# A change to a kernel

A Trainium2 kernel in Tile. Each change is traced through the code before it is run; then its result is given, and at the end why.

## The inputs

From the reference program:

~~~python
D_MODEL = 1024
BATCH = 1
SEQ = 256
DEPTH = 2
N_HEADS_MLA = 8
MLA_QK_NOPE = 64
MLA_QK_ROPE = 32
MLA_V = 64
MLA_Q_RANK = 768
MLA_KV_RANK = 256
MLA_QK = MLA_QK_NOPE + MLA_QK_ROPE
N_HEADS_SB = 8
SB_HEAD = 64
N_HEADS_MOBA = 8
MOBA_HEAD = 64
MOBA_BLOCK = 256
MOBA_TOPK = 3
MOBA_Q_CHUNK = 32
Q_BLOCK = 128
ROPE_THETA = 500000.0
PARTIAL_ROPE_DIM = MOBA_HEAD // 4
D_FF = 4 * D_MODEL
N_BRANCH = 3
EPS = 1e-6
NEG_INF = -1e30
W_MLA = N_HEADS_MLA * MLA_V
W_SB = N_HEADS_SB * SB_HEAD
W_MOBA = N_HEADS_MOBA * MOBA_HEAD
IN_SPLITS = (MLA_Q_RANK, MLA_KV_RANK, MLA_QK_ROPE, 3 * W_SB, 3 * W_MOBA, N_BRANCH * D_MODEL)
D_IN = sum(IN_SPLITS)
SPLIT_POINTS = [int(v) for v in np.cumsum(IN_SPLITS)[:-1]]
kernel_name = "hybrid_mla_stickbreak_moba_adaln"
_drawn_inputs = setup_inputs
def setup_inputs(seed: int = 0) -> dict:
    key = jax.random.key(seed)
    ks = jax.random.split(key, 24)
    f32 = jnp.float32
    def nrm(k, shape, fan_in):
        return jax.random.normal(k, shape, f32) * (fan_in ** -0.5)
    def gain(k, shape):
        return 1.0 + 0.02 * jax.random.normal(k, shape, f32)
    L = DEPTH
    return {
        "x": jax.random.normal(ks[0], (BATCH, SEQ, D_MODEL), f32),
        "c": jax.random.normal(ks[1], (BATCH, D_MODEL), f32),
        "positions": jnp.broadcast_to(jnp.arange(SEQ, dtype=jnp.int32)[None, :], (BATCH, SEQ)),
        "w_ada": nrm(ks[2], (L, D_MODEL, 6 * D_MODEL), D_MODEL),
        "b_ada": 0.02 * jax.random.normal(ks[3], (L, 6 * D_MODEL), f32),
        "norm1_g": gain(ks[4], (L, D_MODEL)),
        "norm2_g": gain(ks[5], (L, D_MODEL)),
        "w_in": nrm(ks[6], (L, D_MODEL, D_IN), D_MODEL),
        "q_norm_g": gain(ks[7], (L, MLA_Q_RANK)),
        "w_uq": nrm(ks[8], (L, MLA_Q_RANK, N_HEADS_MLA * MLA_QK), MLA_Q_RANK),
        "kv_norm_g": gain(ks[9], (L, MLA_KV_RANK)),
        "w_ukv": nrm(ks[10], (L, MLA_KV_RANK, N_HEADS_MLA * (MLA_QK_NOPE + MLA_V)), MLA_KV_RANK),
        "w_o_mla": nrm(ks[11], (L, W_MLA, D_MODEL), W_MLA),
        "w_o_sb": nrm(ks[12], (L, W_SB, D_MODEL), W_SB),
        "w_o_moba": nrm(ks[13], (L, W_MOBA, D_MODEL), W_MOBA),
        "w_out": nrm(ks[14], (L, D_MODEL, D_MODEL), D_MODEL),
        "w_ff1": nrm(ks[15], (L, D_MODEL, D_FF), D_MODEL),
        "w_ff2": nrm(ks[16], (L, D_FF, D_MODEL), D_FF),
        "final_norm_g": gain(ks[17], (D_MODEL,)),
    }
def setup_inputs(seed=0):
    import zlib
    import numpy as np
    out = dict(_drawn_inputs(seed))
    spreads = {}
    factors = {'norm1_g': 5.169, 'norm2_g': 2.8, 'q_norm_g': 8.0, 'kv_norm_g': 8.0, 'final_norm_g': 2.905}
    for name, (base, spread) in spreads.items():
        noise = np.random.default_rng([zlib.crc32(name.encode()), seed]).standard_normal(out[name].shape)
        drawn = base * np.exp(spread * noise) if base else spread * noise
        out[name] = __import__('jax').numpy.asarray(drawn.astype(out[name].dtype))
    for name, factor in factors.items():
        out[name] = (out[name] * factor).astype(out[name].dtype)
    return out
~~~

## The kernel

This version passes the check below.

~~~python
import math
from contextlib import ExitStack
import ml_dtypes
import numpy as np
import concourse.bass as bass
import concourse.tile as tile
from concourse import mybir
from concourse._compat import with_exitstack
F32 = mybir.dt.float32
F32R = mybir.dt.float32r
BF = mybir.dt.bfloat16
I32 = mybir.dt.int32
AF = mybir.ActivationFunctionType
OP = mybir.AluOpType
AX = mybir.AxisListType
L = 2
D = 1024
S = 256
KT = D // 128
EPS = 1e-6
NEG = -1e30
TWO_PI = 2.0 * math.pi
PI_SAFE = 3.1415925
MAGIC = 12582912.0
WS, WB, AHEAD = 3, 3, 2
SW = 4, 4
POOL_SPLIT = 1, 3, 5
WARM = 8, 4, 24
@with_exitstack
def trunk(ctx, tc, xT, cT, pos, inv, signs, masks, vecs, gfin, wada, win, wkpe, wuq, wukv, wo, wout, wff1, wff2, out):
    nc = tc.nc
    cpool = ctx.enter_context(tc.tile_pool(name="const", bufs=1))
    wpool = ctx.enter_context(tc.tile_pool(name="w", bufs=1))
    big = ctx.enter_context(tc.tile_pool(name="big", bufs=1))
    work = ctx.enter_context(tc.tile_pool(name="work", bufs=1))
    psum = ctx.enter_context(tc.tile_pool(name="psum", bufs=1, space=bass.MemoryType.PSUM))
    def mmps(name):
        return psum.tile([128, 2, 256], F32, name=name, tag="mm", bufs=3)
    def atps(name):
        return psum.tile([128, 2, 512], F32, name=name, tag="at", bufs=2)
    def msps(name):
        return psum.tile([128, 512], F32, name=name, tag="ms", bufs=1)
    def slot(name, dt=F32, shape=(128, 8, 256)):
        return big.tile(list(shape), dt, name=name, tag="slot", bufs=8)
    def t512(name, dt=F32):
        return work.tile([128, 2, 256], dt, name=name, tag="t512", bufs=4)
    def t768(name, dt=F32):
        return work.tile([128, 2, 384], dt, name=name, tag="t768", bufs=4)
    def t256(name):
        return work.tile([128, 256], F32, name=name, tag="t256", bufs=5)
    invs = cpool.tile([128, 2], F32, name="invs")
    x = cpool.tile([128, KT, S], F32, name="x")
    ct = cpool.tile([128, KT], F32, name="ct")
    cb = cpool.tile([128, D], F32, name="cb")
    vec = cpool.tile([128, L, 72], F32, name="vec")
    gf = cpool.tile([128, KT], F32, name="gf")
    posi = work.tile([128, S], I32, name="posi", tag="t256", bufs=5)
    msk = cpool.tile([128, 3, 128], BF, name="msk")
    ident_b, mask_sm, mask_sb = (msk[:, i, :] for i in range(3))
    csr = cpool.tile([128, 3, 128], F32R, name="csr")
    upper, rot_m, rot_b = (csr[:, i, :] for i in range(3))
    neg_ones = cpool.tile([128, 128], F32R, name="negs")
    ident = cpool.tile([128, 128], F32, name="ident")
    minus = neg_ones.bitcast(F32)
    nc.sync.dma_start(ct, cT)
    nc.sync.dma_start(ident, signs[:, 3, :])
    def bc(ap):
        return ap[:, None, :].to_broadcast([128, 2, ap.shape[-1]])
    tab = cpool.tile([128, 4, S], F32, name="tab")
    cosm, cosb, sinm, sinb = (tab[:, i, :] for i in range(4))
    def table_angles():
        posf = t256("posf")
        nc.vector.tensor_copy(posf, posi)
        c1 = 6.28125
        c2 = np.array([TWO_PI - c1], np.float32).view(np.uint32)
        c2 = float((c2 & np.uint32(0xFFFFF000)).view(np.float32)[0])
        c3 = TWO_PI - c1 - c2
        ang, n = t512("ang"), t512("turns")
        for i in range(2):
            nc.vector.tensor_scalar(ang[:, i, :], posf, invs[:, i:i + 1], None, op0=OP.mult)
        nc.vector.tensor_scalar(n, ang, 1.0 / TWO_PI, MAGIC, op0=OP.mult, op1=OP.add)
        nc.vector.tensor_scalar(n, n, MAGIC, None, op0=OP.subtract)
        return ang, n, (c1, c2, c3)
    def tables(ang, n, cs):
        for f in cs:
            nc.vector.scalar_tensor_tensor(ang, n, -f, ang, op0=OP.mult, op1=OP.add)
        nc.vector.tensor_scalar(ang, ang, PI_SAFE, -PI_SAFE, op0=OP.min, op1=OP.max)
        nc.scalar.activation(tab[:, 0:2, :], ang, AF.Abs)
        nc.scalar.activation(tab[:, 2:4, :], ang, AF.Sin)
        nc.scalar.activation(tab[:, 0:2, :], tab[:, 0:2, :], AF.Sin, scale=-1.0, bias=quarter)
        nc.scalar.preload_act_table_set(joint)
    eps = cpool.tile([128, 1], F32, name="eps")
    nc.vector.memset(eps, EPS)
    quarter = cpool.tile([128, 1], F32, name="quarter")
    nc.vector.memset(quarter, math.pi / 2)
    joint = "natural_log_exp_and_others"
    tc.keep_in_program_order(nc.scalar.preload_act_table_set(joint))
    def sigmoid(dst, src, tmp):
        nc.scalar.activation(tmp, src, AF.Abs)
        nc.scalar.activation(tmp, tmp, AF.Exp, scale=-1.0)
        nc.scalar.activation(tmp, tmp, AF.Ln, bias=1.0)
        nc.vector.scalar_tensor_tensor(tmp, src, 0.0, tmp, op0=OP.min, op1=OP.subtract)
        nc.scalar.activation(dst, tmp, AF.Exp)
    tc.no_sync_barrier()
    class Job:
        def __init__(self, src, f, parts, raw=False):
            self.src, self.f, self.parts, self.raw = src, f, parts, raw
    jobs = []
    side = []
    state = {"dma": 0, "split": 0}
    PIECES = 4
    def fetch(i):
        job = jobs[i]
        job.ws = wpool.tile([128, 2048], F32, name="ws", tag="ws", bufs=WS)
        o = 0
        for src in (job.src if isinstance(job.src, list) else [job.src]):
            n = src.shape[-1]
            nc.sync.dma_start(job.ws[:, o:o + n], src)
            o += n
            yield
    def fetch_to(i):
        while state["dma"] <= min(i, len(jobs) - 1):
            for _ in fetch(state["dma"]):
                pass
            state["dma"] += 1
    def split_piece():
        i, pc = divmod(state["split"], PIECES)
        if i >= len(jobs):
            return
        job = jobs[i]
        if job.raw:
            state["split"] += PIECES
            return
        if pc == 0:
            job.wh = wpool.tile([128, 2048], F32R, name="wh", tag="wh", bufs=WB)
            job.wl = wpool.tile([128, 2048], F32R, name="wl", tag="wl", bufs=WB)
        n = job.f // PIECES
        a = slice(pc * n, pc * n + n)
        nc.scalar.activation(job.wh[:, a], job.ws[:, a], AF.Copy)
        eng = nc.gpsimd if i in POOL_SPLIT else nc.vector
        eng.tensor_sub(job.wl[:, a], job.ws[:, a], job.wh[:, a].bitcast(F32))
        state["split"] += 1
    def split_to(i, pc):
        while state["split"] < min(PIECES * i + pc, PIECES * len(jobs)):
            split_piece()
    def pump():
        for g in list(side[:2]):
            if g[1] > 0:
                g[1] -= 1
                continue
            try:
                g[1] = next(g[0])
            except StopIteration:
                side.remove(g)
    def drain():
        while side:
            pump()
    def spawn(g):
        side.append([g, 0])
    def run(i):
        job = jobs[i]
        fetch_to(i + WS - 1)
        n = len(job.parts)
        split_to(i, PIECES)
        for j, part in enumerate(job.parts):
            split_to(i + AHEAD, PIECES * j // n + 1)
            part(*((job.ws,) if job.raw else (job.wh, job.wl)))
            split_to(i + AHEAD, PIECES * (j + 1) // n)
            pump()
    def split(dh, dl, src):
        nc.scalar.activation(dh, src, AF.Copy)
        nc.vector.tensor_sub(dl, src, dh.bitcast(F32))
    mods = [cpool.tile([128, 48], F32, name=f"mod{l}") for l in range(L)]
    def ada(l, b, ws):
        for i in range(2):
            w = ws[:, i * D:i * D + D]
            nc.vector.scalar_tensor_tensor(w, w, 1.0, cb, op0=OP.mult, op1=OP.mult,
                                           accum_out=mods[l][:, 2 * b + i:2 * b + i + 1])
        s = slice(2 * b, 2 * b + 2)
        nc.vector.tensor_add(mods[l][:, s], mods[l][:, s], vec[:, l, s])
    def ada_jobs(l, chunk):
        for b in (2 * chunk, 2 * chunk + 1):
            pending.append(Job(wada[l, b], 2048, [lambda ws, b=b: ada(l, b, ws)], raw=True))
    pending = []
    every = {"n": 0, "k": 2}
    def add_job(job):
        jobs.append(job)
        every["n"] += 1
        if pending and every["n"] % every["k"] == 0:
            jobs.append(pending.pop(0))
    def flush():
        while pending:
            jobs.append(pending.pop(0))
    def col(l, sec, kt):
        return mods[l][:, sec * 8 + kt:sec * 8 + kt + 1]
    class Rms:
        def __init__(self, n):
            self.n, self.i, self.acc, self.late = n, 0, None, []
        def square(self, a, b, keep=False):
            sq = t512("sq")
            nc.scalar.activation(sq[:, 0, :], a, AF.Square)
            nc.scalar.activation(sq[:, 1, :], b, AF.Square)
            if keep:
                self.late += [sq[:, 0, :], sq[:, 1, :]]
            elif self.i == 0:
                self.acc = work.tile([128, S], F32, name="sacc", tag="rr", bufs=2)
                nc.vector.tensor_add(self.acc, sq[:, 0, :], sq[:, 1, :])
            else:
                nc.vector.tensor_add(sq[:, 0, :], sq[:, 0, :], sq[:, 1, :])
                nc.vector.tensor_add(self.acc, self.acc, sq[:, 0, :])
            self.i += 1
        def square_late(self, a):
            sq = t256("sql")
            nc.scalar.activation(sq, a, AF.Square)
            self.late.append(sq)
        def sum(self):
            self.ps = mmps("ssum")[:, 0, :]
            terms = ([self.acc] if self.acc is not None else []) + self.late
            for i, t in enumerate(terms):
                nc.tensor.matmul(self.ps, minus, t, start=i == 0, stop=i == len(terms) - 1)
        def root(self):
            v, y, y2, z = (t256(n) for n in ("v", "y", "y2", "yh"))
            nc.scalar.activation(y, self.ps, AF.Ln, scale=-1.0 / self.n, bias=eps)
            nc.scalar.activation(v, self.ps, AF.Identity, scale=-1.0 / self.n, bias=eps)
            nc.scalar.activation(y, y, AF.Exp, scale=-0.5)
            nc.scalar.activation(y2, y, AF.Square)
            nc.scalar.activation(z, y, AF.Copy, scale=-0.5)
            nc.vector.tensor_mul(v, v, y2)
            r = work.tile([128, S], F32, name="rr", tag="rr", bufs=2)
            nc.vector.scalar_tensor_tensor(r, v, -3.0, z, op0=OP.add, op1=OP.mult)
            return r
    hh = cpool.tile([128, KT, S], F32R, name="hh")
    hl = cpool.tile([128, KT, S], F32R, name="hl")
    def x_pair(u):
        return x[:, 2 * u, :], x[:, 2 * u + 1, :]
    def gain(l, gofs, sc, ks=(0, KT), gs=None):
        if gs is None:
            gs = cpool.tile([128, KT], F32, name=f"gs{l}{sc}")
        a, b = ks
        nc.vector.scalar_tensor_tensor(gs[:, a:b], mods[l][:, sc * 8 + a:sc * 8 + b], 1.0,
                                       vec[:, l, gofs + a:gofs + b], op0=OP.add, op1=OP.mult)
        return gs
    def modulate(l, r, gs, sh, ks=range(KT)):
        ts = {}
        for k in list(ks) + [None]:
            if k is not None:
                ts[k] = t256("ht")
                nc.vector.scalar_tensor_tensor(ts[k], x[:, k, :], gs[:, k:k + 1], r, op0=OP.mult, op1=OP.mult)
                nc.scalar.activation(hh[:, k, :], ts[k], AF.Identity, bias=col(l, sh, k))
            if k is None or k > ks[0]:
                b = ks[-1] if k is None else k - 1
                nc.vector.scalar_tensor_tensor(hl[:, b, :], ts[b], col(l, sh, b), hh[:, b, :].bitcast(F32),
                                               op0=OP.add, op1=OP.subtract)
    def mm3(o, wh, wl, ah, al, first, last):
        nc.tensor.matmul(o, wh, ah, start=first, stop=False)
        nc.tensor.matmul(o, wh, al, start=False, stop=False)
        nc.tensor.matmul(o, wl, ah, start=False, stop=last)
    def half(ps, i, wh, wl, kts, ncol, c, ah, al):
        for k in range(kts):
            c0 = k * ncol + c
            mm3(ps[:, i, :], wh[:, c0:c0 + 128], wl[:, c0:c0 + 128], ah[:, k, :], al[:, k, :],
                k == 0, k == kts - 1)
    def job(src, f, kts, act, done, ncol=256, before=None, outer=False):
        cell = {}
        def part(j, i):
            def go(wh, wl):
                if i == 0:
                    if j == 0 and before:
                        before()
                    cell["ps"] = mmps("ps")
                ah, al = act()
                half(cell["ps"], i, wh, wl, kts, ncol, j * 256 + i * 128, ah, al)
                if i == 1:
                    done(cell["ps"], j)
            return go
        def both(wh, wl):
            ps = mmps("ps")
            ah, al = act()
            for k in range(kts):
                for i in range(2):
                    c = k * ncol + i * 128
                    for n, (w, a) in enumerate(((wh, ah), (wh, al), (wl, ah))):
                        nc.tensor.matmul(ps[:, i, :], w[:, c:c + 128], a[:, k, :],
                                         start=i == 0 and k == 0 and n == 0, stop=k == kts - 1 and n == 2,
                                         skip_group_check=True)
            done(ps, 0)
        if outer:
            add_job(Job(src, f, [both]))
            return
        add_job(Job(src, f, [part(j, i) for j in range(min(ncol, 512) // 256) for i in range(2)]))
    def v_job(src, cell, u, done=None):
        st = {}
        def part(t):
            def go(wh, wl):
                if t == 0:
                    if u == 0:
                        cell["v"] = work.tile([128, 2, 512], F32, name="v", tag="v", bufs=2)
                    st["ps"] = mmps("vps")
                ps = st["ps"]
                for k in range(KT):
                    s = slice(k * 256, k * 256 + 256)
                    mm3(ps[:, t, :], hh[:, k, t * 128:t * 128 + 128], hl[:, k, t * 128:t * 128 + 128],
                        wh[:, s], wl[:, s], k == 0, k == KT - 1)
                if t == 1:
                    nc.scalar.activation(cell["v"][:, :, u * 256:u * 256 + 256], ps, AF.Copy)
                    if done:
                        done()
            return go
        add_job(Job(src, 2048, [part(0), part(1)]))
    def v_part(ps, t, wh, wl, o, ks):
        for k in ks:
            s = slice(o, o + 256)
            o += 256
            for n, (a, w) in enumerate(((hh, wh), (hh, wl), (hl, wh))):
                nc.tensor.matmul(ps[:, t, :], a[:, k, t * 128:t * 128 + 128], w[:, s],
                                 start=t == 0 and k == 0 and n == 0,
                                 stop=k == KT - 1 and n == 2, skip_group_check=True)
    def first_jobs(qk_done, sbv, start):
        banks = {}
        def bank(u):
            if u not in banks:
                if u < 4:
                    t = atps("first")
                    for n in range(2):
                        banks[u + n] = t[:, n, :].rearrange("p (a b) -> p a b", b=256)
                else:
                    banks[u] = mmps("first")
            return banks[u]
        def part(u, i, o, q):
            def go(wh, wl):
                ps = bank(u)
                ks = range(2 * q, 2 * q + 2)
                if u < 4:
                    for k in ks:
                        c = o + (k - 2 * q) * 256 + i * 128
                        for n, (w, a) in enumerate(((wh, hh), (wh, hl), (wl, hh))):
                            nc.tensor.matmul(ps[:, i, :], w[:, c:c + 128], a[:, k, :],
                                             start=i == 0 and k == 0 and n == 0,
                                             stop=k == KT - 1 and n == 2, skip_group_check=True)
                    if q == 3 and i:
                        qk_done(u)(ps, 0)
                else:
                    v_part(ps, i, wh, wl, o, ks)
                    if q == 3 and i:
                        if u == 4:
                            sbv["v"] = work.tile([128, 2, 512], F32, name="v", tag="v", bufs=2)
                        nc.scalar.activation(sbv["v"][:, :, (u - 4) * 256:(u - 3) * 256], ps, AF.Copy)
                        if u == 5:
                            start()
            return go
        for q in range(4):
            for us in (range(4), range(4, 6)):
                jobs.append(Job([win[0, u][:, q * 512:q * 512 + 512] for u in us], 512 * len(us),
                                [part(u, i, 512 * (u - us[0]), q) for u in us for i in range(2)]))
    def av(pT, v, p, oh, ol):
        po = mmps("po")
        for h in range(2):
            d = slice(64 * h, 64 * h + 64)
            vc = slice(p * 128 + 64 * h, p * 128 + 64 * h + 64)
            nc.tensor.matmul(po[d, 0, :], v[:, 0, vc], pT[:, h, 0:256], start=True, stop=False,
                             tile_position=(0, 64 * h))
        for h in range(2):
            d = slice(64 * h, 64 * h + 64)
            vc = slice(p * 128 + 64 * h, p * 128 + 64 * h + 64)
            nc.tensor.matmul(po[d, 0, 128:256], v[:, 1, vc], pT[:, h, 256:384], start=False, stop=True,
                             tile_position=(0, 64 * h))
        split(oh[:, p, :], ol[:, p, :], po[:, 0, :])
    def masked(ps, cols, mask, stop):
        nc.tensor.matmul(ps[:, cols], ident_b, mask, start=False, stop=stop, skip_group_check=True)
    def sb_attn(qk, v, p, out):
        z = atps("z")
        for s in range(2):
            for h in range(2):
                d = slice(64 * h, 64 * h + 64)
                q, k = qk[d, 2 * p, :], qk[d, 2 * p + 1, :]
                if s == 0:
                    nc.tensor.matmul(z[:, h, 0:256], k[:, 0:128], q, start=True, stop=False, skip_group_check=True)
                else:
                    nc.tensor.matmul(z[:, h, 256:384], k[:, 128:256], q[:, 128:256], start=False, stop=False,
                                     skip_group_check=True)
        for h in range(2):
            for c in (0, 256):
                masked(z[:, h, :], slice(c, c + 128), mask_sb, True)
        l = t768("l")
        zv = z[:, :, 0:384]
        nc.scalar.activation(l, zv, AF.Abs)
        nc.scalar.activation(l, l, AF.Exp, scale=-1.0)
        nc.scalar.activation(l, l, AF.Ln, bias=1.0)
        nc.vector.scalar_tensor_tensor(l, zv, 0.0, l, op0=OP.max, op1=OP.add)
        lh, ll = t768("lh", F32R), t768("ll", F32R)
        split(lh, ll, l)
        yield 1
        for h in range(2):
            for o, n, w, c in ((0, 256, upper, 0), (128, 128, neg_ones, 256), (256, 128, upper, 256)):
                for t in (lh, ll):
                    nc.tensor.matmul(z[:, h, o:o + n], w, t[:, h, c:c + n], start=False, stop=t is ll,
                                     skip_group_check=True)
        a = t768("a")
        nc.scalar.activation(a, zv, AF.Exp)
        yield 0
        av(a, v, p, *out)
    def sm_attn(qs, ks, v, p, o, scale):
        s = atps("s")
        for h in range(2):
            nc.tensor.matmul(s[:, h, 0:128], qs[h][:, 0:128], ks[h][:, 0:128], start=True, stop=False,
                             skip_group_check=True)
        for h in range(2):
            nc.tensor.matmul(s[:, h, 128:384], qs[h][:, 128:256], ks[h], start=False, stop=False,
                             skip_group_check=True)
        for h in range(2):
            for c in (0, 256):
                masked(s[:, h, :], slice(c, c + 128), mask_sm, True)
        st = work.tile([128, 12], F32, name="st", tag="st", bufs=4)
        nc.vector.tensor_reduce(st[:, 0:2], s[:, :, 0:128], axis=AX.X, op=OP.max)
        nc.vector.tensor_reduce(st[:, 2:4], s[:, :, 128:384], axis=AX.X, op=OP.max)
        nc.vector.tensor_scalar(st[:, 4:8], st[:, 0:4], -scale, None, op0=OP.mult)
        e = t768("e")
        for i, (a, b) in enumerate(((0, 128), (128, 384))):
            for h in range(2):
                c = 2 * i + h
                nc.scalar.activation(e[:, h, a:b], s[:, h, a:b], AF.Exp, scale=scale,
                                     bias=st[:, 4 + c:5 + c], accum_out=st[:, 8 + c:9 + c])
        yield 0
        nc.vector.reciprocal(st[:, 0:4], st[:, 8:12])
        for i, (a, b) in enumerate(((0, 128), (128, 384))):
            for h in range(2):
                c = 2 * i + h
                nc.vector.tensor_scalar(e[:, h, a:b], e[:, h, a:b], st[:, c:c + 1], None, op0=OP.mult)
        yield 0
        pt = atps("pt")
        for h in range(2):
            nc.tensor.transpose(pt[:, h, 0:128], e[:, h, 0:128], ident)
            nc.tensor.transpose(pt[:, h, 128:256], e[:, h, 128:256], ident)
            nc.tensor.transpose(pt[:, h, 256:384], e[:, h, 256:384], ident)
        pT = t768("pT")
        nc.scalar.activation(pT, pt[:, :, 0:384], AF.Copy)
        yield 0
        av(pT, v, p, *o)
    def otile(name):
        t = slot(name, F32R)
        return t[:, 0:4, :], t[:, 4:8, :]
    def hact():
        return hh, hl
    def rope(ps, dst, n, rot, co, si, t1=None):
        raw, rl = t512("raw", F32R), t512("rl", F32R)
        split(raw[:, :n, :], rl[:, :n, :], ps[:, :n, :])
        if t1 is None:
            t1 = t512("t1")
        nc.vector.tensor_mul(t1[:, :n, :], ps[:, :n, :], co[:, None, :].to_broadcast([128, n, S]))
        yield 0
        rp = mmps("rp")
        nc.tensor.matmul(rp[:, :n, :], rot, raw[:, :n, :], start=True, stop=False)
        nc.tensor.matmul(rp[:, :n, :], rot, rl[:, :n, :], start=False, stop=True)
        t2 = t512("t2")
        nc.vector.tensor_mul(t2[:, :n, :], rp[:, :n, :], si[:, None, :].to_broadcast([128, n, S]))
        dst(t1, t2)
    def seam_warm(n):
        if n:
            ps = mmps("warm").rearrange("p a b -> p (a b)")[:, :384]
        for _ in range(n):
            nc.tensor.matmul(ps, ident_b, msk.rearrange("p a b -> p (a b)"), start=True, stop=True)
    def layer(l):
        T = {}
        mark = len(jobs)
        def sb_done(p):
            def done(ps, j):
                if p == 0:
                    T["sbqk"] = slot("sbqk")
                nc.scalar.activation(T["sbqk"][:, 2 * p, :], ps[:, 0, :], AF.Copy, scale=0.125)
                nc.vector.tensor_copy(T["sbqk"][:, 2 * p + 1, :], ps[:, 1, :])
            return done
        sbv, mbv = {}, {}
        def start_sb():
            T["osb"] = otile("osb")
            for p in range(4):
                spawn(sb_attn(T["sbqk"], sbv["v"], p, T["osb"]))
        if l == 0:
            first_jobs(sb_done, sbv, start_sb)
        else:
            for p in range(4):
                job(win[l, p], 2048, KT, hact, sb_done(p), outer=p == 0)
            v_job(win[l, 4], sbv, 0)
            v_job(win[l, 5], sbv, 1, start_sb)
        def mb_done(p):
            def done(ps, j):
                if p == 0:
                    T["mbqk"] = slot("mbqk")
                def fin(t1, t2):
                    nc.vector.tensor_add(t1, t1, t2)
                side.insert(0, [rope(ps, fin, 2, rot_b, cosb, sinb, T["mbqk"][:, 2 * p:2 * p + 2, :]), 0])
            return done
        for c in range(4, 10) if l == 0 else range(6, 12):
            ada_jobs(l, c)
        for p in range(4):
            job(win[l, 6 + p], 2048, KT, hact, mb_done(p))
        def start_mb():
            T["omb"] = otile("omb")
            for p in range(4):
                qs = [T["mbqk"][64 * h:64 * h + 64, 2 * p, :] for h in range(2)]
                ks = [T["mbqk"][64 * h:64 * h + 64, 2 * p + 1, :] for h in range(2)]
                spawn(sm_attn(qs, ks, mbv["v"], p, T["omb"], 0.125))
        v_job(win[l, 10], mbv, 0)
        v_job(win[l, 11], mbv, 1, start_mb)
        def lat_norm(k0, n, gofs):
            lat, lh, ll = T["lat"], T["lh"], T["ll"]
            q = Rms(n * 128)
            for u in range(n // 2):
                q.square(lat[:, k0 + 2 * u, :], lat[:, k0 + 2 * u + 1, :])
                yield 0
            q.sum()
            r = q.root()
            yield 0
            for k in range(n):
                t = t256("lt")
                nc.vector.scalar_tensor_tensor(t, lat[:, k0 + k, :], vec[:, l, gofs + k:gofs + k + 1], r,
                                               op0=OP.mult, op1=OP.mult)
                split(lh[:, k0 + k, :], ll[:, k0 + k, :], t)
                if k % 2:
                    yield 0
        def lat_done(u):
            def done(ps, j):
                if u == 0:
                    T["lat"] = slot("lat")
                    T["lh"] = slot("lath", F32R)
                    T["ll"] = slot("latl", F32R)
                nc.scalar.activation(T["lat"][:, 2 * u:2 * u + 2, :], ps, AF.Copy)
                if u == 0:
                    side.insert(0, [lat_norm(0, 2, 70), 0])
                if u == 3:
                    side.insert(0, [lat_norm(2, 6, 64), 0])
            return done
        for u in range(4):
            job(win[l, 12 + u], 2048, KT, hact, lat_done(u))
        def gate_done(b, u):
            def done(ps, j):
                if u == 0:
                    T["g", b] = slot("gate")
                g = T["g", b][:, 2 * u:2 * u + 2, :]
                sigmoid(g, ps, g)
            return done
        def gates(b):
            for u in range(4):
                job(win[l, 16 + 4 * b + u], 2048, KT, hact, gate_done(b, u))
        def oproj(b, key, mode):
            def done(u2):
                def d(ps, j):
                    if mode == 0 and u2 == 0 and j == 0:
                        T["m"] = slot("merged")
                    if mode == 2 and u2 == 0 and j == 0:
                        T["mh"], T["ml"] = slot("mh", F32R), slot("ml", F32R)
                    m, g = T["m"], T["g", b]
                    s = slice(4 * u2 + 2 * j, 4 * u2 + 2 * j + 2)
                    if mode == 0:
                        nc.vector.tensor_mul(m[:, s, :], g[:, s, :], ps)
                    else:
                        t = t512("otmp")
                        nc.vector.tensor_mul(t, g[:, s, :], ps)
                        nc.vector.tensor_add(m[:, s, :], m[:, s, :], t)
                    if mode == 2:
                        split(T["mh"][:, s, :], T["ml"][:, s, :], m[:, s, :])
                return d
            for u2 in range(2):
                job(wo[l, b, u2], 2048, 4, lambda: T[key], done(u2), ncol=512,
                    before=(drain if mode == 2 and u2 == 0 else None))
        cell = {}
        def kpe(wh, wl):
            T["km"] = slot("km")
            ps = mmps("kpe")
            half(ps, 0, wh, wl, KT, 128, 0, hh, hl)
            def fin(raw, t2):
                nc.vector.tensor_add(raw[:, 0, :], raw[:, 0, :], t2[:, 0, :])
                nc.vector.tensor_copy(T["km"][64:96, :, :], raw[64:96, 0:1, :].to_broadcast([32, 8, 256]))
            side.insert(0, [rope(ps, fin, 1, rot_m, cosm, sinm), 0])
        add_job(Job(wkpe[l], 1024, [kpe]))
        gates(1)
        nope_done = lambda key: lambda u: lambda ps, j: [
            nc.scalar.activation(T[key][0:64, 4 * (u + j) + 2 * i + h, :], ps[64 * h:64 * h + 64, i, :], AF.Copy)
            for i in range(2) for h in range(2)]
        kv = []
        def ukv(j, i):
            def go(wh, wl):
                if i == 0:
                    cell["kn"] = mmps("kn")
                half(cell["kn"], i, wh, wl, 2, 1024, j * 256 + i * 128, T["lh"], T["ll"])
                if i == 1:
                    nope_done("km")(0)(cell["kn"], j)
            return go
        def mla_v(t):
            def go(wh, wl):
                if t == 0:
                    cell["mv"] = work.tile([128, 2, 512], F32, name="mv", tag="v", bufs=2)
                ps = mmps("mvps")
                for k in range(2):
                    s = slice(k * 1024 + 512, k * 1024 + 1024)
                    mm3(ps, T["lh"][:, k, t * 128:t * 128 + 128], T["ll"][:, k, t * 128:t * 128 + 128],
                        wh[:, s], wl[:, s], k == 0, k == 1)
                nc.scalar.activation(cell["mv"][:, t, :], ps.rearrange("p a b -> p (a b)"), AF.Copy)
            return go
        add_job(Job(wukv[l], 2048, [ukv(0, 0), ukv(0, 1), ukv(1, 0), ukv(1, 1), mla_v(0), mla_v(1)]))
        def qlat():
            return T["lh"][:, 2:8, :], T["ll"][:, 2:8, :]
        def qpe_done(ps, j):
            T["qm"] = slot("qm")
            def fin(raw, t2):
                nc.vector.tensor_add(raw, raw, t2)
                for i in range(2):
                    for h in range(4):
                        nc.vector.tensor_copy(T["qm"][64:96, 4 * i + h, :], raw[32 * h:32 * h + 32, i, :])
            side.insert(0, [rope(ps, fin, 2, rot_m, cosm, sinm), 0])
        def start_mla():
            T["omla"] = otile("omla")
            for p in range(4):
                qs = [T["qm"][0:96, 2 * p + h, :] for h in range(2)]
                ks = [T["km"][0:96, 2 * p + h, :] for h in range(2)]
                spawn(sm_attn(qs, ks, cell["mv"], p, T["omla"], 1.0 / math.sqrt(96.0)))
        def qn_done(u):
            def done(ps, j):
                nope_done("qm")(u)(ps, j)
                if u == 1:
                    start_mla()
            return done
        job(wuq[l, 0], 1536, 6, qlat, qpe_done)
        for u in range(2):
            job(wuq[l, 1 + u], 1536, 6, qlat, qn_done(u))
        oproj(1, "osb", 0)
        gates(2)
        oproj(2, "omb", 1)
        gates(0)
        oproj(0, "omla", 2)
        rms = {}
        def x_one(k, ps, sec):
            nc.vector.scalar_tensor_tensor(x[:, k, :], ps, col(l, sec, k), x[:, k, :], op0=OP.mult, op1=OP.add)
        def final(k, sec):
            if l + 1 < L or sec == 2:
                return
            if k == 0:
                rms["xg"] = slot("xg")
            nc.gpsimd.tensor_scalar(rms["xg"][:, k, :], x[:, k, :], gf[:, k:k + 1], None, op0=OP.mult)
        def x_done(u, ps, sec):
            if u == 0:
                rms["q"] = Rms(D)
            for i in range(2):
                x_one(2 * u + i, ps[:, i, :], sec)
                final(2 * u + i, sec)
            rms["q"].square(*x_pair(u))
        def x_last(i, ps, sec):
            def go():
                x_one(6 + i, ps, sec)
                final(6 + i, sec)
                rms["q"].square_late(x[:, 6 + i, :])
            if i == 0:
                go()
            else:
                rms["last"] = go
        def wout_done(u):
            return lambda ps, j: x_done(u, ps, 2)
        def mact():
            return T["mh"], T["ml"]
        def wout_last(i):
            def go(wh, wl):
                ps = mmps("xl")
                half(ps, 0, wh, wl, KT, 256, i * 128, T["mh"], T["ml"])
                x_last(i, ps[:, 0, :], 2)
            return go
        for u in range(3):
            job(wout[l, u], 2048, KT, mact, wout_done(u))
        add_job(Job(wout[l, 3], 2048, [wout_last(0), wout_last(1)]))
        flush()
        def seam(then):
            def go():
                drain()
                tc.no_sync_barrier()
                with tc.manual_schedule():
                    gs = gain(l, 56, 4) if then == 2 else gain(l + 1, 48, 1) if then == 1 else None
                    rms["last"]()
                    if then:
                        seam_warm(SW[0])
                    rms["q"].sum()
                    if then:
                        seam_warm(SW[1])
                    r = rms["q"].root()
                    if then == 2:
                        modulate(l, r, gs, 3)
                    elif then == 1:
                        modulate(l + 1, r, gs, 0)
                    else:
                        for u in range(4):
                            o = t512("out")
                            nc.vector.tensor_mul(o, rms["xg"][:, 2 * u:2 * u + 2, :], bc(r))
                            nc.sync.dma_start(out[:, 2 * u:2 * u + 2, :], o)
                tc.no_sync_barrier()
            return go
        ff = {}
        def f1_done(g, u):
            def done(ps, j):
                if u == 0:
                    ff["h"], ff["l"] = slot("fh", F32R), slot("fl", F32R)
                r = t512("rl")
                nc.scalar.activation(r, ps, AF.Relu)
                s = slice(2 * u, 2 * u + 2)
                nc.scalar.activation(ff["h"][:, s, :], r, AF.Square)
                nc.vector.tensor_mul(r, r, r)
                nc.vector.tensor_sub(ff["l"][:, s, :], r, ff["h"][:, s, :].bitcast(F32))
            return done
        def f2(g, u, i):
            def go(wh, wl):
                if g == 0 and u == 0 and i == 0:
                    ff["acc"] = [atps(f"ff{n}") for n in range(2)]
                if u == 0 and i == 0:
                    ff["cur"] = ff["nh"], ff["nl"]
                fh, fl = ff["cur"]
                if g == 0 and u == 3 and i == 1:
                    ff["xl"] = msps("xl")[:, 0:256]
                own = u == 3 and i == 1
                o = ff["xl"] if own else ff["acc"][u // 2][:, u % 2, i * 256:i * 256 + 256]
                for k in range(KT):
                    c0 = k * 256 + i * 128
                    st = g == 0 and k == 0 and (i == 0 or own)
                    en = g == 3 and k == KT - 1
                    nc.tensor.matmul(o, wh[:, c0:c0 + 128], fh[:, k, :], start=st, stop=False, skip_group_check=True)
                    nc.tensor.matmul(o, wh[:, c0:c0 + 128], fl[:, k, :], start=False, stop=False,
                                     skip_group_check=True)
                    nc.tensor.matmul(o, wl[:, c0:c0 + 128], fh[:, k, :], start=False, stop=en, skip_group_check=True)
                if g == 3 and u == 3:
                    x_last(i, o, 5)
                elif g == 3 and i == 1:
                    x_done(u, ff["acc"][u // 2][:, u % 2, :].rearrange("p (a b) -> p a b", b=256), 5)
            return go
        def ff1(g):
            for u in range(4):
                job(wff1[l, 4 * g + u], 2048, KT, hact, f1_done(g, u), outer=g == 0 and u == 0)
        def ff2(g):
            for u in (0, 2, 1, 3):
                add_job(Job(wff2[l, 4 * g + u], 2048, [f2(g, u, 0), f2(g, u, 1)]))
        hook(len(jobs), seam(2))
        if l == 0:
            for l2, c in ((0, 10), (0, 11), (1, 0), (1, 1), (1, 2), (1, 3), (1, 4), (1, 5)):
                ada_jobs(l2, c)
        ff1(0)
        def latch():
            ff["nh"], ff["nl"] = ff["h"], ff["l"]
        hook(len(jobs), latch)
        ff1(1)
        ff2(0)
        hook(len(jobs), latch)
        ff1(2)
        ff2(1)
        hook(len(jobs), latch)
        ff1(3)
        ff2(2)
        hook(len(jobs), latch)
        ff2(3)
        flush()
        hook(len(jobs), seam(1 if l + 1 < L else 0))
    hooks = {}
    def hook(i, f):
        hooks.setdefault(i, []).append(f)
    for l in range(L):
        layer(l)
    with tc.manual_schedule():
        wsrc = csr[:, 0:2, :].bitcast(BF).rearrange("p a b -> p (a b)")
        nc.vector.memset(wsrc, 0.0)
        nc.gpsimd.dma_start(posi, bass.AP(tensor=pos.tensor, offset=pos.offset, ap=[[0, 128], [1, S]]))
        nc.gpsimd.dma_start(invs, inv)
        neg = t256("neg")
        nc.gpsimd.memset(neg[:, :128], -1.0)
        nc.gpsimd.tensor_copy(neg_ones, neg[:, :128])
        first_ada = {}
        def ada_fetch(q):
            for b in (4 + q, q):
                t = slot("adaw").rearrange("p a b -> p (a b)")
                nc.sync.dma_start(t, wada[0, b])
                first_ada[b] = t
        for h in range(2):
            nc.sync.dma_start(x[:, 4 * h:4 * h + 4, :], xT[:, 4 * h:4 * h + 4, :])
        ada_fetch(0)
        nc.sync.dma_start(vec, vecs)
        fetch_to(1)
        ada_fetch(1)
        fetch_to(2)
        ada_fetch(2)
        wps = mmps("warm").rearrange("p a b -> p (a b)")
        def warm(n):
            for _ in range(n):
                nc.tensor.matmul(wps, wsrc[:, :128], wsrc, start=True, stop=True)
        warm(WARM[0])
        cd = cpool.tile([128, KT], F32, name="cd")
        nc.scalar.activation(cd, ct, AF.Exp, scale=-1.0)
        nc.vector.tensor_scalar(cd, cd, 1.0, None, op0=OP.add)
        nc.vector.reciprocal(cd, cd)
        nc.vector.tensor_mul(cd, cd, ct)
        diag = work.tile([128, KT, 128], F32, name="diag", tag="v", bufs=2)
        for k in range(KT):
            nc.vector.tensor_scalar(diag[:, k, :], ident, cd[:, k:k + 1], -1.0, op0=OP.mult, op1=OP.mult)
        ang = table_angles()
        cps = atps("cps")
        for h in range(2):
            nc.tensor.matmul(cps[:, h, :], minus, diag[:, 4 * h:4 * h + 4, :], start=True, stop=True)
        warm(WARM[1])
        rq = Rms(D)
        for u in range(4):
            rq.square(*x_pair(u), keep=True)
            if u == 1:
                for h in range(2):
                    nc.scalar.activation(cb[:, 512 * h:512 * h + 512], cps[:, h, :], AF.Copy)
        rq.sum()
        warm(WARM[2])
        ada(0, 4, first_ada[4])
        r = rq.root()
        ada(0, 0, first_ada[0])
        nc.gpsimd.dma_start(csr[:, 0:3, :], signs[:, 0:3, :])
        def start_job(i):
            split_to(i, PIECES)
            for part in jobs[i].parts:
                part(jobs[i].wh, jobs[i].wl)
        gs0 = gain(0, 48, 1, (0, 2))
        for q in range(4):
            if q:
                ada(0, 4 + q, first_ada[4 + q])
                ada(0, q, first_ada[q])
                gain(0, 48, 1, (2 * q, 2 * q + 2), gs0)
            if q < 3:
                split_to(2 * q, 1)
            modulate(0, r, gs0, 0, range(2 * q, 2 * q + 2))
            if q < 3:
                start_job(2 * q)
                start_job(2 * q + 1)
                fetch_to(2 * q + 4)
                if q == 0:
                    ada_fetch(3)
                    nc.sync.dma_start(msk, masks)
                    nc.sync.dma_start(gf, gfin)
        split_to(6, PIECES)
        split_to(7, PIECES)
        tables(*ang)
    tc.no_sync_barrier()
    for i in range(6, len(jobs)):
        for f in hooks.get(i, []):
            f()
        run(i)
    for f in hooks.get(len(jobs), []):
        f()
def constants():
    f = np.float32
    sg = np.zeros((128, 4, 128), f)
    mk = np.zeros((128, 3, 128), f)
    p = np.arange(128)
    q, k = p[:, None], p[None, :]
    sg[:, 0] = np.where(q >= k, -1.0, 0.0)
    for i, group, half in ((1, 32, 16), (2, 64, 8)):
        for g0 in range(0, 128, group):
            for j in range(half):
                sg[g0 + half + j, i, g0 + j] = -1.0
                sg[g0 + j, i, g0 + half + j] = 1.0
    sg[:, 3] = np.eye(128, dtype=f)
    mk[:, 0] = np.eye(128, dtype=f)
    mk[:, 1] = np.where(k <= q, 0.0, NEG)
    mk[:, 2] = np.where(q < k, 0.0, NEG)
    theta = f(500000.0)
    inv_m = theta ** (-np.arange(0, 32, 2, dtype=f) / f(32))
    inv_b = theta ** (-np.arange(0, 16, 2, dtype=f) / f(16))
    inv = np.stack([inv_m[p % 16], np.where(p % 64 < 16, inv_b[p % 8], f(0))], axis=1)
    return np.ascontiguousarray(inv, dtype=f), sg, mk.astype(ml_dtypes.bfloat16)
def pack(w, cols, kt=None):
    k, n = w.shape[-2:]
    w = w.reshape(w.shape[:-2] + (k // 128, 128, n // cols, cols))
    ax = list(range(w.ndim - 4))
    b = w.ndim - 4
    w = w.transpose(ax + [b + 2, b + 1, b, b + 3])
    return np.ascontiguousarray(w.reshape(w.shape[:-2] + (-1,)))
def columns(v):
    v = v.reshape(v.shape[:-1] + (-1, 128))
    return np.swapaxes(v, -1, -2)
def layout(i):
    a = {k: np.asarray(v) for k, v in i.items()}
    d = {}
    d["xT"] = np.ascontiguousarray(a["x"][0].T.reshape(KT, 128, S).transpose(1, 0, 2))
    d["cT"] = np.ascontiguousarray(columns(a["c"][0]))
    d["pos"] = np.ascontiguousarray(a["positions"])
    d["inv"], d["signs"], d["masks"] = constants()
    vec = np.concatenate([columns(a[n]) for n in ("b_ada", "norm1_g", "norm2_g", "q_norm_g", "kv_norm_g")], axis=-1)
    d["vecs"] = np.ascontiguousarray(vec.transpose(1, 0, 2))
    d["gfin"] = np.ascontiguousarray(columns(a["final_norm_g"]))
    w = a["w_ada"].reshape(L, D, 24, 2, 128).transpose(0, 2, 4, 3, 1)
    d["wada"] = np.ascontiguousarray(w.reshape(L, 24, 128, 2048))
    w = a["w_in"]
    ql, ckv, kpe, sb, mb, gt = np.split(w, [768, 1024, 1056, 2592, 4128], axis=-1)
    def heads(t):
        q, k, v = np.split(t, 3, axis=-1)
        qk = np.stack([q.reshape(L, D, 4, 128), k.reshape(L, D, 4, 128)], axis=3).reshape(L, D, 1024)
        return np.concatenate([qk, v], axis=-1)
    d["win"] = pack(np.concatenate([heads(sb), heads(mb), ckv, ql, gt], axis=-1), 256)
    d["wkpe"] = pack(np.concatenate([kpe] * 4, axis=-1), 128)[:, 0]
    uq = a["w_uq"].reshape(L, 768, 8, 96)
    d["wuq"] = pack(np.concatenate([uq[..., 64:].reshape(L, 768, 256), uq[..., :64].reshape(L, 768, 512)],
                                   axis=-1), 256)
    ukv = a["w_ukv"].reshape(L, 256, 8, 128)
    d["wukv"] = pack(np.concatenate([ukv[..., :64].reshape(L, 256, 512), ukv[..., 64:].reshape(L, 256, 512)],
                                    axis=-1), 1024)[:, 0]
    d["wo"] = pack(np.stack([a["w_o_mla"], a["w_o_sb"], a["w_o_moba"]], axis=1), 512)
    d["wout"] = pack(a["w_out"], 256)
    d["wff1"] = pack(a["w_ff1"], 256)
    w = a["w_ff2"].reshape(L, 4, 1024, 1024)
    d["wff2"] = np.ascontiguousarray(pack(w, 256).reshape(L, 16, 128, 2048))
    return d
NAMES = ["xT", "cT", "pos", "inv", "signs", "masks", "vecs", "gfin", "wada", "win", "wkpe", "wuq", "wukv", "wo", "wout",
         "wff1", "wff2"]
def kernel(**inputs):
    import concourse.bacc as bacc
    from concourse.bass_utils import run_bass_kernel_spmd
    d = layout(inputs)
    nc = bacc.Bacc("TRN2", target_bir_lowering=False, num_devices=1)
    args = [nc.dram_tensor(n, d[n].shape, mybir.dt.from_np(d[n].dtype), kind="ExternalInput").ap() for n in NAMES]
    o = nc.dram_tensor("outT", (128, KT, S), F32, kind="ExternalOutput").ap()
    with tile.TileContext(nc) as tc:
        trunk(tc, *args, o)
    r = run_bass_kernel_spmd(nc, [{n: d[n] for n in NAMES}], core_ids=[0])
    y = np.asarray(r.results[0]["outT"])
    return np.ascontiguousarray(y.transpose(1, 0, 2).reshape(D, S).T)[None]
~~~

## The check

Each version is built for the chip and then run in the instruction-level simulator with its race detector on. The run must end, and the outputs must be finite and agree with the reference within bounds. A version can fail by a data race, a semaphore race, a deadlock, NaN or inf, wrong values, a read of memory that it has not written, or a refusal by the build. The simulator fills memory that was never written with NaN and refuses most reads of bytes that still belong to an earlier tile. Tile gives a tile its slot at its first write; tiles of one tag take their slots in the order in which the code first writes them, while other ready work may be reordered; a deadlock over slots is found when the kernel is built.

## Change 1, to the kernel above

~~~diff
--- before.py
+++ after.py
@@ -25,6 +25,7 @@
 WS, WB, AHEAD = 3, 3, 2
 SW = 4, 4
 POOL_SPLIT = 1, 3, 5
+TAB_AT = 8
 WARM = 8, 4, 24
 @with_exitstack
 def trunk(ctx, tc, xT, cT, pos, inv, signs, masks, vecs, gfin, wada, win, wkpe, wuq, wukv, wo, wout, wff1, wff2, out):
@@ -75,7 +76,7 @@
         c2 = np.array([TWO_PI - c1], np.float32).view(np.uint32)
         c2 = float((c2 & np.uint32(0xFFFFF000)).view(np.float32)[0])
         c3 = TWO_PI - c1 - c2
-        ang, n = t512("ang"), t512("turns")
+        ang, n = tab[:, 2:4, :], tab[:, 0:2, :]
         for i in range(2):
             nc.vector.tensor_scalar(ang[:, i, :], posf, invs[:, i:i + 1], None, op0=OP.mult)
         nc.vector.tensor_scalar(n, ang, 1.0 / TWO_PI, MAGIC, op0=OP.mult, op1=OP.add)
@@ -337,8 +338,9 @@
                             nc.tensor.matmul(ps[:, i, :], w[:, c:c + 128], a[:, k, :],
                                              start=i == 0 and k == 0 and n == 0,
                                              stop=k == KT - 1 and n == 2, skip_group_check=True)
-                    if q == 3 and i:
-                        qk_done(u)(ps, 0)
+                    if q == 3 and i and u % 2:
+                        for n in (u - 1, u):
+                            qk_done(n)(bank(n), 0)
                 else:
                     v_part(ps, i, wh, wl, o, ks)
                     if q == 3 and i:
@@ -832,8 +834,13 @@
                     nc.sync.dma_start(gf, gfin)
         split_to(6, PIECES)
         split_to(7, PIECES)
-        tables(*ang)
     tc.no_sync_barrier()
+    def late_tables():
+        tc.no_sync_barrier()
+        with tc.manual_schedule():
+            tables(*ang)
+        tc.no_sync_barrier()
+    hook(TAB_AT, late_tables)
     for i in range(6, len(jobs)):
         for f in hooks.get(i, []):
             f()
~~~

### Trace

1. The diff, hunk by hunk.
- Hunk 1 adds the constant `TAB_AT = 8`, used as a job index.
- Hunk 2 moves `ang` and `n` out of two `t512` tiles into `tab[:, 2:4, :]` and `tab[:, 0:2, :]`, both fp32 [128, 2, 256] in the const pool.
- Hunk 3 delays `qk_done` in `first_jobs`: it runs only for odd `u`, for banks `u - 1` and `u`. It touches the two `at` PSUM tiles and `T["sbqk"]` (tag `slot`).
- Hunk 4 removes `tables(*ang)` from the opening manual block and hooks it before job 8, between two `no_sync_barrier` calls, in its own `manual_schedule`.

2. Hunk 2, `table_angles`. `cosm, cosb, sinm, sinb` are `tab` planes 0, 1, 2, 3. The loop writes `ang[:, 0, :]` (plane 2) as `posf * invs[:, 0:1]` and `ang[:, 1, :]` (plane 3) as `posf * invs[:, 1:2]`. Then `tensor_scalar(n, ang, 1.0 / TWO_PI, MAGIC, ...)` reads planes 2:4 and writes planes 0:2. Per partition, `n` covers bytes 0 to 2047 of `tab` and `ang` covers bytes 2048 to 4095. Does a single-source op overlap its input partly? The two ranges are disjoint. `tensor_scalar(n, n, MAGIC, None, ...)` is exactly in place. All four planes are written before the first read of any of them. Both operands are SBUF fp32 starting at partition 0, legal for VectorE.

3. Hunk 2, `tables` with the aliasing. Three trips of `scalar_tensor_tensor(ang, n, -f, ang, ...)`, f = c1 = 6.28125, c2, c3, read planes 0:2 and 2:4 and write 2:4. The clamp is in place on 2:4. Is `n` overwritten while still needed?
- `activation(tab[:, 0:2, :], ang, AF.Abs)` writes |ang| over `n`. The last read of `n` is the third reduction trip, and the Abs also depends on the clamp that follows it, so `n` is dead.
- `activation(tab[:, 2:4, :], ang, AF.Sin)` now runs in place over `ang`. The Abs read of `ang` comes earlier in the code. The Trainium skill, PSUM — Partial Sum Buffer, states that the ScalarE queue is strict FIFO, and Tile records the write-after-read on `tab`.
- The last activation turns |ang| into sin(π/2 − |ang|), which is cos(ang), in planes 0:2.

The four planes end with cos m, cos b, sin m and sin b, the same values as before.

4. Tag `t512` loses two tiles. Before, `ang`, `turns` and four kept `sq` tiles shared 4 slots, with `ang` and `turns` held until `tables`. That count is 6 against `bufs=4`, with `q.sum()` needing all four `sq` alive, which looks impossible for the passing code. The four `sq` are first written in code order after `ang` and `turns`, so the later two needed slots that only `tables` frees. `tables` depends on `ang`, `n`, `tab` and `quarter`, not on the `sq` tiles. How `manual_schedule` treats this is not among the printed lines. The new count does not depend on that: four `sq` in 4 slots, released by `rq.sum()`. Pressure falls, and no SBUF space is added.

5. Job indices for `TAB_AT`. `first_jobs` appends two jobs per `q`, for q = 0 to 3: jobs 0, 2, 4, 6 hold u = 0..3 and jobs 1, 3, 5, 7 hold u = 4, 5. These use `jobs.append` directly. The next call that appends to `jobs` is `job(win[l, 6 + p], ...)` for p = 0, and `add_job` appends it first, so job 8 is the first MoBA q/k job. The main loop runs `for f in hooks.get(i, []): f()` before `run(i)`, so `late_tables` is traced after `run(7)` and before `run(8)`. `hook(TAB_AT, late_tables)` executes before the loop starts, and `ang` is a local of `trunk` holding the tuple `(ang, n, (c1, c2, c3))`. The seam and latch hooks sit far above index 8.

6. First readers of `tab`. Only `rope` reads `cosb`, `sinb`, `cosm` and `sinm`. The earliest `rope` is inserted by `mb_done(0)` in job 8's second part and first advanced by the following `pump()`. Can anything traced in jobs 6 and 7 read the unfinished planes? Job 6 runs `sb_done`, job 7 runs the V copy and `start_sb`, and the `pump()` after the last part of job 7 advances `sb_attn` for p = 0 and 1. None of these names `tab`. The read in `tensor_mul(t1[:, :n, :], ps[:, :n, :], co...)` therefore follows the final Sin write in trace order and gets its dependency from Tile.

7. State alive across the new barrier. After that `pump()`, `sb_attn` 0 and 1 stand at `yield 1`. Each holds a `z` (tag `at`, 2 of 2 slots) and `lh`, `ll` (tag `t768`). Six `t768` tiles have been traced: l0, lh0, ll0, l1, lh1, ll1. l0 is released once `split` has read it, so lh1 takes its slot. ll1 is the sixth write and needs a slot. The slots hold lh0, ll0, l1 and lh1 at that moment. `nc.vector.tensor_sub(dl, src, dh.bitcast(F32))` writes ll1 while reading l1 and lh1, so neither can be freed for it. lh0 and ll0 are freed only by the `upper` and `neg_ones` matmuls after `yield 1`.

8. Where those matmuls are traced. `g[1] = 1` makes the first `pump()` of job 8 only count down, and the second resumes p = 0. Before the change, Tile could place those later matmuls ahead of the ll1 write as ready work. Now `late_tables` puts `tc.no_sync_barrier()` between them: the ll1 write is traced before the barrier, the releasing matmuls after it. The `seam` hooks call `drain()` before their barrier; `late_tables` does not. The definition of `no_sync_barrier` is not among the printed lines. If the scheduler places nothing from after the barrier until everything before it is placed, ll1 waits for a slot, the slot waits for matmuls behind the barrier, and the barrier waits for ll1. That cycle follows from the slot count of step 7.

9. Hunk 3. `bank(0)` and `bank(1)` are the two banks of one `at` tile, `bank(2)` and `bank(3)` of the other. In job 6, u = 1, i = 1 calls `sb_done(0)` then `sb_done(1)`; u = 3, i = 1 calls p = 2, 3. `T["sbqk"]` is created at p = 0, ahead of the others. Every bank has had k = 6, 7 for both halves by then, and `bank(n)` returns cached entries. All eight planes of `sbqk` are written, so this hunk is sound.

10. The moved Sin work now sits between `sb_attn` activations on ScalarE and ends with `preload_act_table_set(joint)`. The Trainium skill, ScalarE: Activation LUTs, says the back end normally puts a table load before each activation that needs one; the cost is time only.

11. Weighing. Values, first writes and the evacuation order are intact. The one fault found is the `t768` demand of five live tiles against 4 slots on the near side of an undrained barrier, which does not depend on data or timing. The forecast is a slot deadlock reported when the kernel is built; a pass would need the barrier to let the later matmuls be placed first.

Verdict before the run: it deadlocks (chance of passing: 17 in 100).

### Result

The version deadlocked.

~~~text
DeadlockException: Deadlock detected!
Tile ll_756 (needed by I-758, InstTensorTensor from kernel.py::173) is waiting for a slot of tag 't768' of pool 'work' (bufs=4); all of that tag's slots are held by l_750, lh_737, lh_755, ll_738.
If the tiles on a line above must be live at the same time, raise bufs= for their tag or give some of them another tag.
  line 922, in kernel: with tile.TileContext(nc) as tc:
~~~

## Trying a fix

Steps 7 and 8 found this fault: `ll_756` lacks a `t768` slot, with `lh_737` and `ll_738` held for matmuls behind the barrier. `TAB_AT = 7` puts the barrier before `start_sb` spawns anything, so no half-finished `sb_attn` straddles it, and needs no drain.

~~~diff
--- before.py
+++ after.py
@@ -26,5 +26,5 @@
 SW = 4, 4
 POOL_SPLIT = 1, 3, 5
-TAB_AT = 8
+TAB_AT = 7
 WARM = 8, 4, 24
 @with_exitstack
~~~

Before job 7 `side` is empty and no `t768` tile has been written, so both attention streams and their releasing matmuls lie after the fence. Open there are `T["sbqk"]` (one `slot` tile of 8) and, as at the barrier before job 6 with its jobs, the `mm` banks of u = 4 and 5 and the weights of jobs 7 and 8; `wh`, `wl` and `ws` stay at three. `tables` takes no new slot and still precedes `rope`. A second fault hidden by the deadlock is the remaining, small risk. Chance of passing: 91 in 100.

The patched version passed the check.

The pass confirms that with `TAB_AT = 7` the tables can be fenced without a slot cycle; the patched version was not run on a chip. That the barrier holds the matmuls back guesses at its unprinted definition, and the pass does not separate it from `manual_schedule`. The patch cures the fault for the check. It gives up the place before job 8; a `drain()` before the fence is another candidate. Hunk 3 was not tested alone.

## Why change 1 failed

The rule is a count per tag, taken at each instruction before a scheduling fence that needs a slot: the tiles written so far whose last reader is traced after the fence, together with that instruction's own tiles, each counted once, must fit in `bufs`. It comes from slot allocation at first write together with a fence that holds later work back. Here two paused `sb_attn` generators bring it, at the write of `ll1`, to five against four.

Before the change the same six `t768` tiles were traced with no fence between jobs 7 and 8, so the releasing matmuls could be placed first, and each `seam` calls `drain()` before its own barrier. That the wrapper of two barriers and `manual_schedule` holds later work back follows from the message, and the pass with no generator paused there agrees.

On a chip. The build stops while the instructions are being ordered, so no program exists and nothing reaches a chip.

The trace in hindsight. Steps 7 and 8 decided it: their slot count and the matmuls traced behind the fence hold. Step 4 was false in one claim that the verdict does not rest on: `q.sum()` does not need all four `sq` alive. Each of its matmuls reads one plane, so the first `sq` can be released after its own two matmuls, and `tables` is not the only thing that can free a slot for the later two. Step 2 was false in saying that all four planes are written before the first read of any of them: the `tensor_scalar` that first writes planes 0:2 reads planes 2:4. Each plane is written before its own first read, which is what the aliasing needs.

Step 8 rested on the unprinted definition of `no_sync_barrier`. The patched version keeps the `tab` aliasing, the delayed `qk_done` and the wrapper in `late_tables`, and moves only `TAB_AT`; its pass agrees with the conclusions of steps 2, 3 and 9 in the simulator only.

To carry over. When a change adds a scheduling fence, such as the wrapper in `late_tables`, while generators are paused at a yield, take each instruction before the fence that needs a slot. Count per tag the tiles written so far whose last reader is traced after the fence, together with that instruction's own tiles, each once. If the count exceeds `bufs`, expect the build to deadlock; a `drain()` ahead of the fence changes the count, because it traces those readers before it.
